# A change to a kernel

A Trainium2 kernel in Tile for eight cores. Each change is traced through the code before it is run; then its result is given, and at the end why.

## The reference

~~~python
import jax, jax.numpy as jnp
from jax import lax
import numpy as np
D_MODEL = 1024
BATCH = 1
SEQ = 1024
DEPTH = 1
N_META = 16
D_MIX = D_MODEL
HEAD_DIM = 64
D_ATTN = D_MIX // 2
N_ATTN_HEADS = D_ATTN // HEAD_DIM
D_CONV = D_MIX - D_ATTN
N_CONV_GROUPS = D_CONV // HEAD_DIM
CONV_WIDTH = 3
D_FF = 4 * D_MODEL
Q_BLOCK = 128
EPS = 1e-5
NEG_INF = -1e30
D_IN_PROJ = 3 * D_ATTN + N_ATTN_HEADS + 3 * D_CONV
kernel_name = "hymba_fox_shortconv_block"
def rms_norm(x, g):
    xf = x.astype(jnp.float32)
    y = xf * lax.rsqrt(jnp.mean(xf * xf, axis=-1, keepdims=True) + EPS)
    return (y * g.astype(jnp.float32)).astype(x.dtype)
def head_rms_norm(y, n_groups, g):
    b, l, c = y.shape
    yf = y.astype(jnp.float32).reshape(b, l, n_groups, c // n_groups)
    yf = yf * lax.rsqrt(jnp.mean(yf * yf, axis=-1, keepdims=True) + EPS)
    return (yf.reshape(b, l, c) * g.astype(jnp.float32)).astype(y.dtype)
def forgetting_attention(q, k, v, log_f):
    L = q.shape[1]
    cum = jnp.cumsum(log_f.astype(jnp.float32), axis=1).transpose(0, 2, 1)
    scale = HEAD_DIM ** -0.5
    n_blocks = (L - N_META) // Q_BLOCK
    bounds = [(0, N_META)] + [(N_META + i * Q_BLOCK, N_META + (i + 1) * Q_BLOCK)
                              for i in range(n_blocks)]
    outs = []
    for lo, hi in bounds:
        qb, kb, vb = q[:, lo:hi], k[:, :hi], v[:, :hi]
        s = jnp.einsum('bqhd,bkhd->bhqk', qb, kb,
                       preferred_element_type=jnp.float32) * scale
        decay = cum[:, :, lo:hi, None] - cum[:, :, None, :hi]
        causal = jnp.arange(hi)[None, :] <= jnp.arange(lo, hi)[:, None]
        s = jnp.where(causal, s + decay, NEG_INF)
        p = jax.nn.softmax(s, axis=-1)
        outs.append(jnp.einsum('bhqk,bkhd->bqhd', p.astype(vb.dtype), vb))
    return jnp.concatenate(outs, axis=1)
def causal_depthwise_conv(u, w):
    L = u.shape[1]
    up = jnp.pad(u, ((0, 0), (CONV_WIDTH - 1, 0), (0, 0)))
    y = w[0] * up[:, 0:L]
    for kk in range(1, CONV_WIDTH):
        y = y + w[kk] * up[:, kk:kk + L]
    return y
def setup_float32(seed: int = 0) -> dict:
    key = jax.random.key(0)
    ks = jax.random.split(key, 14)
    f32 = jnp.float32
    x = jax.random.normal(ks[0], (BATCH, SEQ, D_MODEL), f32)
    meta_tokens = jax.random.normal(ks[1], (N_META, D_MODEL), f32)
    norm_mix_g = 1.0 + 0.02 * jax.random.normal(ks[2], (DEPTH, D_MODEL), f32)
    w_in = jax.random.normal(ks[3], (DEPTH, D_MODEL, D_IN_PROJ), f32) * D_MODEL ** -0.5
    b_f = (jnp.linspace(1.0, 6.0, N_ATTN_HEADS, dtype=f32)[None, :]
           + 0.1 * jax.random.normal(ks[4], (DEPTH, N_ATTN_HEADS), f32))
    conv_w = jax.random.normal(ks[5], (DEPTH, CONV_WIDTH, D_CONV), f32) * CONV_WIDTH ** -0.5
    out_norm_g = 1.0 + 0.02 * jax.random.normal(ks[6], (DEPTH, D_MIX), f32)
    w_out = jax.random.normal(ks[7], (DEPTH, D_MIX, D_MODEL), f32) * D_MIX ** -0.5
    norm_mlp_g = 1.0 + 0.02 * jax.random.normal(ks[8], (DEPTH, D_MODEL), f32)
    w_ff1 = jax.random.normal(ks[9], (DEPTH, D_MODEL, D_FF), f32) * D_MODEL ** -0.5
    w_ff2 = jax.random.normal(ks[10], (DEPTH, D_FF, D_MODEL), f32) * D_FF ** -0.5
    final_norm_g = 1.0 + 0.02 * jax.random.normal(ks[11], (D_MODEL,), f32)
    return {"x": x, "meta_tokens": meta_tokens, "norm_mix_g": norm_mix_g, "w_in": w_in,
            "b_f": b_f, "conv_w": conv_w, "out_norm_g": out_norm_g, "w_out": w_out,
            "norm_mlp_g": norm_mlp_g, "w_ff1": w_ff1, "w_ff2": w_ff2,
            "final_norm_g": final_norm_g}
def reference_float32(x, meta_tokens, norm_mix_g, w_in, b_f, conv_w, out_norm_g, w_out,
              norm_mlp_g, w_ff1, w_ff2, final_norm_g):
    B = x.shape[0]
    meta = jnp.broadcast_to(meta_tokens.astype(x.dtype)[None], (B, N_META, D_MODEL))
    h = jnp.concatenate([meta, x], axis=1)
    L = h.shape[1]
    split_at = [D_ATTN, 2 * D_ATTN, 3 * D_ATTN, 3 * D_ATTN + N_ATTN_HEADS,
                3 * D_ATTN + N_ATTN_HEADS + D_CONV, 3 * D_ATTN + N_ATTN_HEADS + 2 * D_CONV]
    for layer in range(DEPTH):
        xn = rms_norm(h, norm_mix_g[layer])
        proj = jnp.einsum('bld,de->ble', xn, w_in[layer])
        q, k, v, f_logit, b_gate, c_gate, u = jnp.split(proj, split_at, axis=-1)
        log_f = jax.nn.log_sigmoid(f_logit.astype(jnp.float32) + b_f[layer].astype(jnp.float32))
        hs = (B, L, N_ATTN_HEADS, HEAD_DIM)
        y_attn = forgetting_attention(q.reshape(hs), k.reshape(hs), v.reshape(hs), log_f)
        y_attn = y_attn.reshape(B, L, D_ATTN)
        y_conv = b_gate * causal_depthwise_conv(c_gate * u, conv_w[layer].astype(u.dtype))
        y = jnp.concatenate([head_rms_norm(y_attn, N_ATTN_HEADS, out_norm_g[layer, :D_ATTN]),
                             head_rms_norm(y_conv, N_CONV_GROUPS, out_norm_g[layer, D_ATTN:])],
                            axis=-1)
        h = h + jnp.einsum('ble,ed->bld', y, w_out[layer])
        hn = rms_norm(h, norm_mlp_g[layer])
        a = jnp.square(jax.nn.relu(jnp.einsum('bld,df->blf', hn, w_ff1[layer])))
        h = h + jnp.einsum('blf,fd->bld', a, w_ff2[layer])
    h = rms_norm(h, final_norm_g)
    return h[:, N_META:]
_drawn_inputs = setup_float32
def setup_float32(seed=0):
    import zlib
    import numpy as np
    out = dict(_drawn_inputs(seed))
    spreads = {}
    factors = {'out_norm_g': 3.647, 'norm_mlp_g': 3.935, 'final_norm_g': 2.827}
    for name, (base, spread) in spreads.items():
        noise = np.random.default_rng([zlib.crc32(name.encode()), seed]).standard_normal(out[name].shape)
        drawn = base * np.exp(spread * noise) if base else spread * noise
        out[name] = __import__('jax').numpy.asarray(drawn.astype(out[name].dtype))
    for name, factor in factors.items():
        out[name] = (out[name] * factor).astype(out[name].dtype)
    return out
def setup_inputs():
    return {k: jnp.asarray(v).astype(jnp.bfloat16) for k, v in setup_float32(0).items()}
def reference(**inputs):
    out = reference_float32(**{k: v.astype(jnp.float32) for k, v in inputs.items()})
    return jax.tree.map(lambda v: v.astype(jnp.bfloat16), out)
~~~

## The kernel

This version passes the check below. Parts that the changes do not touch are left out, as marked.

~~~python
from contextlib import ExitStack
import concourse.bass as bass
from concourse import mybir
from concourse.libnrt import PhysicalAddress, get_dma_mask_from_physical, logical_to_physical_core_id
BF = mybir.dt.bfloat16
F32 = mybir.dt.float32
ALU = mybir.AluOpType
ACTF = mybir.ActivationFunctionType
AX = mybir.AxisListType
NC = 8
RG = [list(range(NC))]
D = 1024
L = 1040
NM = 16
S = 1024
EPS = 1e-5
NEG = -1e30
def input_shard_spec():
    return {}
def kernel(tc, ins, outs):
    nc = tc.nc
    x, meta = ins["x"], ins["meta_tokens"]
# ... lines 23 to 25 left out
    V, A, T, G, SY = nc.vector, nc.scalar, nc.tensor, nc.gpsimd, nc.sync
    pid = SY.partition_id()
    with (
        tc.manual_schedule(),
        tc.tile_pool(name="const", bufs=1) as cp,
        tc.tile_pool(name="psS", bufs=2, space=bass.MemoryType.PSUM) as pS,
        tc.tile_pool(name="psM", bufs=2, space=bass.MemoryType.PSUM) as pM,
        tc.tile_pool(name="psB", bufs=4, space=bass.MemoryType.PSUM) as pB,
        tc.tile_pool(name="wts", bufs=1) as wp,
        tc.tile_pool(name="mid", bufs=1) as mp,
    ):
        def pss(shape, dt=F32):
            return pS.tile(shape, dt, name="pss", tag="S")
        def psm(shape, dt=F32):
            return pM.tile(shape, dt, name="psm", tag="M")
        def psb(shape, dt=F32):
            return pB.tile(shape, dt, name="psb", tag="B")
        warm = cp.tile([128, 512], BF, name="warm")
        V.memset(warm[:], 1.0)
        epsf = cp.tile([128, 1], F32, name="epsf")
        V.memset(epsf[:], EPS)
        def rsq(o, i, scale, bias):
            A.activation(o, i, ACTF.Ln, scale=scale, bias=bias)
            A.activation(o, o, ACTF.Exp, scale=-0.5)
        A.preload_act_table_set("natural_log_exp_and_others")
        w1s = wp.tile([128, 8, 4096], BF, name="w1s")
        w2s = wp.tile([128, 16, 1024], BF, name="w2s")
        qT = mp.tile([128, S], BF, name="qT")
        kT = mp.tile([128, L], BF, name="kT")
        cS = mp.tile([128, L], BF, name="cS")
        cu = mp.tile([128, L], BF, name="cu")
        bS = mp.tile([128, S], BF, name="bS")
        vS = mp.tile([128, 9, 65], BF, name="vS")
        yT = [mp.tile([128, 512], BF, name=f"yT{h}") for h in range(2)]
        yall = [mp.tile([128, 8, 64], BF, name=f"yall{h}") for h in range(2)]
        xres = [mp.tile([128, 512], BF, name=f"xres{h}") for h in range(2)]
        hb = [mp.tile([128, 512], BF, name=f"hb{h}") for h in range(2)]
        h1 = [mp.tile([128, 512], F32, name=f"h1{h}") for h in range(2)]
        hnT = [mp.tile([128, 8, 64], BF, name=f"hnT{h}") for h in range(2)]
        gfin = mp.tile([128, 512], BF, name="gfin")
        gfinq = mp.tile([128, 256], BF, name="gfinq")
        aT = mp.tile([128, 32, 128], BF, name="aT")
        gmix = cp.tile([128, 8], BF, name="gmix")
        gmlp = cp.tile([128, 8], BF, name="gmlp")
        gout = cp.tile([128, 1], BF, name="gout")
        bfb = cp.tile([128, 8], BF, name="bfb")
        cw = cp.tile([128, 3], BF, name="cw")
        wf = cp.tile([128, 8, 8], BF, name="wf")
        with (
            tc.tile_pool(name="early", bufs=1) as ep,
            tc.tile_pool(name="work", bufs=2) as kp,
            ExitStack() as stack,
        ):
            xTc = [ep.tile([128, 8, 256], BF, name=f"xT{c}") for c in range(4)]
            win = ep.tile([128, 8, 3, 128], BF, name="win")
            x0 = ep.tile([128, D], BF, name="x0")
            xm = ep.tile([16, D], BF, name="xm")
            xo = ep.tile([128, 8, 128], BF, name="xo")
            xmT = ep.tile([128, 8, 16], BF, name="xmT")
            vT = ep.tile([64, L], BF, name="vT")
            xn = [ep.tile([128, D], BF, name=f"xn{m}") for m in range(2)]
            wo = ep.tile([128, 8, 1024], BF, name="wo")
            def after(d, prev):
                tc.add_manual_dep(d.ins, prev.ins.name,
                                  mybir.DependencyInfo(mybir.DependencyClass.Sync, mybir.DependencyReason.DATA),
                                  reason="pace")
            wi = w_in[0].rearrange("(k p) e -> p k e", p=128)
            A.dma_start(out=gmix[:], in_=ins["norm_mix_g"][0].rearrange("(k p) -> p k", p=128))
            A.dma_start(out=xm[:], in_=meta[:, :])
            A.dma_start(out=bfb[:], in_=ins["b_f"][0:1, :].partition_broadcast(128).rearrange("p a b -> p (a b)"))
            SY.dma_start(out=x0[:], in_=x[0, bass.ds(pid * 128, 128), :])
            SY.dma_start(out=wf[:], in_=wi[:, :, 1536:1544])
            def load_win(s, b):
                return SY.dma_start(out=win[:, :, s, 64 * b:64 * b + 64], in_=wi[:, :, bass.ds(pid * 64 + 512 * s + 1544 * b, 64)])
            for s, b in ((0, 0), (0, 1), (1, 0), (1, 1), (2, 0)):
                load_win(s, b)
            queue = []
            def weights(out, in_):
                d = SY.dma_start(out=out, in_=in_)
                if len(queue) >= 4:
                    after(d, queue[-4])
                queue.append(d)
                return d
            w1r = w1[0].rearrange("(k p) f -> p k f", p=128)
            w2r = w2[0].rearrange("(k p) f -> p k f", p=128)
            def later_loads(trigger):
                d = load_win(2, 1)
                after(d, trigger)
                d = SY.dma_start(out=cw[64:128, :], in_=ins["conv_w"][0, :, bass.ds(pid * 64, 64)].rearrange("a p -> p a"))
                og = ins["out_norm_g"][0].rearrange("(p a) -> p a", a=1)
                SY.dma_start(out=gout[0:64, :], in_=og[bass.ds(pid * 64, 64), :])
                SY.dma_start(out=gout[64:128, :], in_=og[bass.ds(pid * 64 + 512, 64), :])
                wo_r = w_out[0].rearrange("(h c p) n -> h p c n", h=2, p=64)
                for c in range(0, 8, 2):
                    for b in range(2):
                        weights(wo[64 * b:64 * b + 64, c:c + 2, :], wo_r[b][:, c:c + 2, :])
                SY.dma_start(out=gmlp[:], in_=ins["norm_mlp_g"][0].rearrange("(k p) -> p k", p=128))
                for b in range(2):
                    SY.dma_start(out=xres[0][64 * b:64 * b + 64, :], in_=x[0, bass.ds(pid * 64, 64), 512 * b:512 * b + 512])
                for q in range(4):
                    SY.dma_start(out=xres[1][32 * q:32 * q + 32, :].rearrange("t (u d) -> t u d", u=2),
                                 in_=x[0, bass.ds(pid * 64 + 512, 64), 256 * q:256 * q + 256].rearrange("(u t) d -> t u d", u=2))
                gf = ins["final_norm_g"].rearrange("(a d) -> a d", a=1)
                for b in range(2):
                    SY.dma_start(out=gfin[64 * b:64 * b + 64, :],
                                 in_=gf[:, 512 * b:512 * b + 512].partition_broadcast(64).rearrange("p a d -> p (a d)"))
                for q in range(4):
                    SY.dma_start(out=gfinq[32 * q:32 * q + 32, :],
                                 in_=gf[:, 256 * q:256 * q + 256].partition_broadcast(32).rearrange("p a d -> p (a d)"))
                for f0 in range(0, 4096, 512):
                    for k in range(0, 8, 2):
                        weights(w1s[:, k:k + 2, f0:f0 + 512], w1r[:, k:k + 2, f0:f0 + 512])
                for j in range(16):
                    weights(w2s[:, j:j + 1, :], w2r[:, j:j + 1, :])
            ident = cp.tile([128, 128], BF, name="ident")
            G.memset(ident[:], 0.0)
            G.affine_select(out=ident[:], in_=ident[:], compare_op=ALU.not_equal, fill=1.0,
                            base=0, pattern=[[-1, 128]], channel_multiplier=1)
            z = cp.tile([128, 2, 8], F32, name="z")
# ... lines 145 to 149 left out
            tri = cp.tile([128, 128], F32, name="tri")
# ... lines 151 to 153 left out
            onesf = cp.tile([128, 128], F32, name="onesf")
            G.memset(onesf[:], 1.0)
            gmixf = cp.tile([128, 8], F32, name="gmixf")
            V.tensor_copy(gmixf[:], gmix[:])
            bff = cp.tile([128, 8], F32, name="bff")
            V.tensor_copy(bff[:], bfb[:])
            pref = cp.tile([128, 9], F32, name="pref")
            V.memset(pref[:, 0:1], 0.0)
            zr = mp.tile([128, 8, 2], F32, name="zr")
            cc = stack.enter_context(tc.collective(
                replica_groups=RG, sems=7,
                shared_outs=[t[:] for t in xTc] + [zr[:], yall[0][:], yall[1][:]]))
            def warm_up(n):
                pw = psb([128, 512])
                for _ in range(n):
                    T.matmul(pw[:], lhsT=warm[:, 0:128], rhs=warm[:], start=True, stop=True)
            ss = [kp.tile([128, 2], F32, name=f"ss{m}") for m in range(2)]
            rs = [kp.tile([128, 1], F32, name=f"rs{m}") for m in range(2)]
            rows = [(x0, 128), (xm, 16)]
            def squares(m):
                src, n = rows[m]
                ja = kp.tile([128, 512], BF, name=f"ja{m}", tag="jk")
                jv = kp.tile([128, 512], BF, name=f"jv{m}", tag="jk")
                A.activation(ja[:n, :], src[:n, 0:512], ACTF.Square, accum_out=ss[m][:n, 0:1])
                V.scalar_tensor_tensor(jv[:n, :], src[:n, 512:1024], 1.0, src[:n, 512:1024],
                                       op0=ALU.mult, op1=ALU.mult, accum_out=ss[m][:n, 1:2])
            def inv_rms(m):
                src, n = rows[m]
                V.tensor_tensor(rs[m][:n, :], ss[m][:n, 0:1], ss[m][:n, 1:2], op=ALU.add)
                rsq(rs[m][:n, :], rs[m][:n, :], 1.0 / D, epsf[:n, :])
            warm_up(13)
            squares(1)
            squares(0)
            inv_rms(0)
            for h in range(2):
                V.tensor_scalar(xn[0][:, 512 * h:512 * h + 512], x0[:, 512 * h:512 * h + 512], rs[0][:, 0:1], None, op0=ALU.mult)
            triggers = []
            for h in range(2):
                tp = psm([128, 4, 128], BF)
                for k in range(4):
                    T.transpose(tp[:, k, :], xn[0][:, 512 * h + 128 * k:512 * h + 128 * k + 128], ident[:])
                V.tensor_tensor(xo[:, 4 * h:4 * h + 2, :], tp[:, 0:2, :],
                                gmixf[:, 4 * h:4 * h + 2].unsqueeze(2).broadcast_to([128, 2, 128]), op=ALU.mult)
                for k in range(2, 4):
                    A.activation(xo[:, 4 * h + k, :], tp[:, k, :], ACTF.Copy, scale=gmixf[:, 4 * h + k:4 * h + k + 1])
            for c in range(4):
                inc = cc.remote_dma_broadcast_einops(
                    xTc[c][:], xo[:, 2 * c:2 * c + 2, :].rearrange("p k t -> p (k t)"),
                    remote_sem=cc.sems[c], repeat="R p f -> S p R f")
                triggers.append(cc.last_trigger)
            warm_up(10)
            inv_rms(1)
            V.tensor_scalar(xn[1][:16, :], xm[:, :], rs[1][:16, 0:1], None, op0=ALU.mult)
            tpm = psm([128, 8, 16], BF)
            for k in range(8):
                T.transpose(tpm[:, k, :], xn[1][:16, 128 * k:128 * k + 128], ident[:16, :16])
            V.tensor_tensor(xmT[:], tpm[:], gmixf[:].unsqueeze(2).broadcast_to([128, 8, 16]), op=ALU.mult)
            later_loads(triggers[1])
            pf = psm([128, 2, 8])
            for k in range(8):
                T.matmul(pf[:, 0, :], lhsT=xo[:, k, :], rhs=wf[:, k, :], start=k == 0, stop=k == 7)
            warm_up(2)
            for k in range(8):
                T.matmul(pf[:16, 1, :], lhsT=xmT[:, k, :], rhs=wf[:, k, :], start=k == 0, stop=k == 7)
            V.tensor_tensor(z[:, 0, :], pf[:, 0, :], bff[:], op=ALU.add)
            V.tensor_tensor(z[:16, 1, :], pf[:16, 1, :], bff[:16, :], op=ALU.add)
            ab = cp.tile([128, 2, 8], F32, name="ab")
            A.activation(ab[:], z[:], ACTF.Abs)
            A.activation(ab[:], ab[:], ACTF.Exp, scale=-1.0)
            A.activation(ab[:], ab[:], ACTF.Ln, bias=1.0)
            V.tensor_scalar(z[:], z[:], -1.0, 0.0, op0=ALU.mult, op1=ALU.max)
            nl = cp.tile([128, 8, 2], F32, name="nl")
            V.tensor_tensor(nl[:].rearrange("p s t -> p t s"), z[:], ab[:], op=ALU.add)
            incz = cc.remote_dma_broadcast_einops(zr[:], nl[:].rearrange("p s t -> p (s t)"),
                                                  remote_sem=cc.sems[4], rearrange="R p (S t) -> S p R t")
            for c in range(4):
                cc.wait_inc(cc.sems[c], inc, acquire=[xTc[c][:]])
            cc.wait_inc(cc.sems[4], incz, acquire=[zr[:]])
            maskq = cp.tile([128, 128], BF, name="maskq")
            G.memset(maskq[:], 0.0)
            G.affine_select(out=maskq[:], in_=maskq[:], compare_op=ALU.is_ge, fill=NEG,
                            base=0, pattern=[[-1, 128]], channel_multiplier=1)
            maskk = cp.tile([128, 128], BF, name="maskk")
# ... lines 237 to 240 left out
            onesb = cp.tile([128, 64], BF, name="onesb")
            G.memset(onesb[:], 1.0)
            sqs = cp.tile([128, 1], F32, name="sqs")
            G.memset(sqs[:], 0.125)
            G.memset(sqs[64:65, :], EPS ** 0.5)
            nbias = cp.tile([128, 1], F32, name="nbias")
            G.memset(nbias[:], 0.0)
            G.memset(nbias[64:128, :], EPS)
            pairm = cp.tile([128, 128], F32, name="pairm")
# ... lines 250 to 253 left out
            quadm = cp.tile([128, 128], F32, name="quadm")
            G.memset(quadm[:], 0.0)
            for b in range(-96, 97, 32):
                G.affine_select(out=quadm[:], in_=quadm[:], compare_op=ALU.not_equal, fill=1.0,
                                base=b, pattern=[[-1, 128]], channel_multiplier=1)
            cwf = cp.tile([128, 3], F32, name="cwf")
            G.tensor_copy(cwf[64:128, :], cw[64:128, :])
            goutf = cp.tile([128, 1], F32, name="goutf")
            G.tensor_copy(goutf[:], gout[:])
            gmlpf = cp.tile([128, 8], F32, name="gmlpf")
            G.tensor_copy(gmlpf[:], gmlp[:])
            acc = [[psb([128, 512]) for h in range(2)] for s in range(2)] + [[pss([128, 512]) for h in range(2)]]
            def proj(c, s, h):
                for k in range(2):
                    T.matmul(acc[s][h][:].rearrange("p (r t) -> p r t", r=4), lhsT=win[:, 2 * c + k, s, :],
                             rhs=xTc[c][:, 4 * h:4 * h + 4, 128 * k:128 * k + 128],
                             start=c + k == 0, stop=c == 3 and k == 1)
            def proj_qk(c):
                for s in range(2):
                    for h in range(2):
                        proj(c, s, h)
            proj_qk(0)
            def proj_meta(ss):
                pmt = psm([128, 3, 16])
                for s in ss:
                    for k in range(8):
                        T.matmul(pmt[:, s, :], lhsT=win[:, k, s, :], rhs=xmT[:, k, :], start=k == 0, stop=k == 7)
                return pmt
            pmt = proj_meta([1])
            A.activation(kT[0:64, 0:16], pmt[0:64, 1, :], ACTF.Copy)
            V.tensor_copy(cS[64:128, 0:16], pmt[64:128, 1, :])
            proj_qk(1)
            proj_qk(2)
            nlf = cp.tile([128, 9], F32, name="nlf")
            V.tensor_copy(nlf[:, 0:1], zr[:, 0, 1:2])
            V.tensor_copy(nlf[:, 1:9], zr[:, :, 0])
            V.tensor_tensor_scan(pref[:, 1:9], onesf[:, 0:8], nlf[:, 0:8], 0.0, op0=ALU.mult, op1=ALU.add)
            pc = psm([128, 9])
            T.matmul(pc[:], lhsT=tri[:], rhs=nlf[:], start=True, stop=False)
            T.matmul(pc[:], lhsT=onesf[:], rhs=pref[:], start=False, stop=True)
            cum = cp.tile([128, 9], F32, name="cum")
            V.tensor_copy(cum[:], pc[:])
            csp = cp.tile([128, 9, 3], BF, name="csp")
# ... lines 297 to 318 left out
            nmx = cp.tile([128, 8, 3], F32, name="nmx")
            msp = cp.tile([128, 8], BF, name="msp")
            def neg_max(o, i):
                V.tensor_reduce(o, i, axis=AX.X, op=ALU.max, negate=True)
            def meta_max(h):
                pmm = psm([128, 4, 16])
                for i in range(4):
                    q0 = 512 * h + 128 * i
                    T.matmul(pmm[:, i, :], lhsT=qT[:, q0:q0 + 128], rhs=kT[:, 0:16], start=True, stop=True)
                neg_max(nmx[:, 4 * h:4 * h + 4, 1], pmm[:])
            def row_max(i):
                q = qT[:, 128 * i:128 * i + 128]
                nk = 128 * (i + 1)
                for lo in range(0, nk, 512):
                    ps = psm([128, 512]) if i < 4 else psb([128, 512])
                    n = min(512, nk - lo)
                    diag = lo + n == nk
                    T.matmul(ps[:, :n], lhsT=q, rhs=kT[:, 16 + lo:16 + lo + n], start=True, stop=not diag)
                    if diag:
                        T.matmul(ps[:, n - 128:n], lhsT=ident[:], rhs=maskq[:], start=False, stop=True)
                    neg_max(nmx[:, i, 0:1] if lo == 0 else nmx[:, i, 2:3], ps[:, :n])
            def max_join(h):
                V.tensor_reduce(msp[:, 4 * h:4 * h + 4], nmx[:, 4 * h:4 * h + 4, 0:2 + h], axis=AX.X, op=ALU.min)
            def max_rows(h):
                pt = psm([128, 512])
                for i in range(4):
                    T.matmul(pt[96:97, 128 * i:128 * i + 128], lhsT=msp[:, 4 * h + i:4 * h + i + 1], rhs=ident[:], start=True, stop=True)
                A.activation(qT[96:97, 512 * h:512 * h + 512], pt[96:97, :], ACTF.Copy)
            def v_tokens(h):
                pv = psm([128, 5, 64], BF)
                if h == 0:
                    T.transpose(pv[0:16, 0, :], vT[0:64, 0:16], ident[0:64, 0:64])
                for j in range(4):
                    c0 = 16 + 512 * h + 128 * j
                    T.transpose(pv[:, 1 + j, :], vT[0:64, c0:c0 + 128], ident[0:64, 0:64])
                if h == 0:
                    V.tensor_copy(vS[0:16, 0, 0:64], pv[0:16, 0, :])
                V.tensor_copy(vS[:, 1 + 4 * h:5 + 4 * h, 0:64], pv[:, 1:5, :])
            cs = slice(64, 128)
            t1 = [kp.tile([128, 512], BF, name=f"t1c{h}", bufs=1) for h in range(2)]
            t1g = [kp.tile([128, 512], F32, name=f"t1g{h}", bufs=1) for h in range(2)]
            t2c = [kp.tile([128, 512], BF, name=f"t2c{h}", bufs=1) for h in range(2)]
            def conv_vec(h, part):
                lo, t = 512 * h, t1[h][cs, :]
                if part == 0:
                    V.tensor_scalar(t, cu[cs, lo + 14:lo + 526], cwf[cs, 0:1], None, op0=ALU.mult)
                    V.scalar_tensor_tensor(t, cu[cs, lo + 15:lo + 527], cwf[cs, 1:2], t, op0=ALU.mult, op1=ALU.add)
                else:
                    V.scalar_tensor_tensor(t, cu[cs, lo + 16:lo + 528], cwf[cs, 2:3], t, op0=ALU.mult, op1=ALU.add)
                    V.tensor_tensor(t, t, bS[cs, lo:lo + 512], op=ALU.mult)
            def conv_sq(h):
                A.activation(t2c[h][cs, :], t1[h][cs, :], ACTF.Square, scale=0.125)
                G.tensor_scalar(t1g[h][cs, :], t1[h][cs, :], goutf[cs, 0:1], None, op0=ALU.mult)
            class Attend:
                def __init__(self, h):
                    self.h, self.q, self.n, self.p = h, 512 * h, 4 * h + 5, {}
                def geo(self, j):
                    if j == 0:
                        return 16, self.q, 0
                    return 128, max(self.q, 128 * (j - 1)), 16 + 128 * (j - 1)
                def s(self, j):
                    nk, q0, k0 = self.geo(j)
                    n = self.q + 512 - q0
                    diag = j > 4 * self.h
                    ps = psb([128, 512])
                    T.matmul(ps[:nk, :n], lhsT=kT[:, k0:k0 + nk], rhs=qT[:, q0:q0 + n], start=True, stop=not diag)
                    if diag:
                        T.matmul(ps[:, 0:128], lhsT=ident[:], rhs=maskk[:], start=False, stop=True)
                    p = kp.tile([128, 512], BF, name="p", bufs=3)
                    A.activation(p[:nk, :n], ps[:nk, :n], ACTF.Exp)
                    self.p[j] = p
                def pv(self, j):
                    if j == 0:
                        self.o = pss([65, 512])
                    nk, q0, _ = self.geo(j)
                    T.matmul(self.o[:, q0 - self.q:], lhsT=vS[:nk, j, :], rhs=self.p[j][:nk, :self.q + 512 - q0],
                             start=j == 0, stop=j == self.n - 1)
                def sq(self):
                    self.t2 = kp.tile([128, 512], BF, name="t2", tag="jk")
                    A.activation(self.t2[0:65, :], self.o[:], ACTF.Square, scale=sqs[0:65, 0:1])
                def norm_mm(self):
                    h = self.h
                    self.pn = pn = psm([128, 512])
                    T.matmul(pn[cs, :], lhsT=onesb[cs, :], rhs=t2c[h][cs, :], start=True, stop=True)
                    T.matmul(pn[0:64, :], lhsT=onesb[0:65, :], rhs=self.t2[0:65, :], start=True, stop=True)
                def norm(self):
                    h = self.h
                    rr = kp.tile([128, 512], F32, name="rr")
                    rsq(rr[:], self.pn[:], 1.0, nbias[:])
                    G.tensor_tensor(yT[h][cs, :], t1g[h][cs, :], rr[cs, :], op=ALU.mult)
                    V.scalar_tensor_tensor(yT[h][0:64, :], self.o[0:64, :], goutf[0:64, 0:1], rr[0:64, :], op0=ALU.mult, op1=ALU.mult)
            def share(h):
                inc = cc.remote_dma_broadcast_einops(yall[h][:], yT[h][:], remote_sem=cc.sems[5 + h],
                                                     rearrange="R p (S t) -> S p R t")
                cc.wait_inc(cc.sems[5 + h], inc, acquire=[yall[h][:]])
            rms = {}
            class OutProj:
                def __init__(self, h):
                    self.h = h
# ... lines 418 to 434 left out
                def turn(self):
# ... lines 436 to 442 left out
                    for i in range(2):
                        for s in (2 * i, 2 * i + 1):
                            T.transpose(tp[:, s, :], hb[self.h][:, 128 * s:128 * s + 128], ident[:])
                        if self.h == 0:
                            V.tensor_tensor(hv[:, 2 * i:2 * i + 2], tp[:, 2 * i:2 * i + 2, :].rearrange("p s (b t) -> p s b t", b=2),
                                            gv[:, 2 * i:2 * i + 2].unsqueeze(3).broadcast_to([128, 2, 2, 64]), op=ALU.mult)
                        else:
                            V.tensor_tensor(hv[:, i], tp[:, 2 * i:2 * i + 2, :].rearrange("p s (q t) -> p s q t", q=4),
                                            gv.unsqueeze(3).broadcast_to([128, 2, 4, 32]), op=ALU.mult)
                def sq(self):
                    h = self.h
                    V.tensor_tensor(h1[h][:], self.o[:], xres[h][:], op=ALU.add)
                    hj = kp.tile([128, 512], BF, name="hj", tag="jk")
                    self.s1 = kp.tile([128, 2], F32, name="s1")
                    for u in range(2):
                        c = slice(256 * u, 256 * u + 256)
                        A.activation(hj[:, c], h1[h][:, c], ACTF.Square, accum_out=self.s1[:, u:u + 1])
                def scale(self):
                    h = self.h
                    pp = psm([128, 2])
                    if h == 0:
                        for u in range(2):
                            T.matmul(pp[:, 0:1], lhsT=pairm[:], rhs=self.s1[:, u:u + 1], start=u == 0, stop=u == 1)
                    else:
                        T.matmul(pp[:], lhsT=quadm[:], rhs=self.s1[:], start=True, stop=True)
                    r = rms[h] = mp.tile([128, 2], F32, name=f"r1{h}")
                    A.activation(r[:, 0:1 + h], pp[:, 0:1 + h], ACTF.Ln, scale=1.0 / D, bias=epsf[:])
                    A.activation(r[:, 0:1 + h], r[:, 0:1 + h], ACTF.Exp, scale=-1.0)
            class Ff1:
                def __init__(self, h):
                    self.h = h
                def mm(self, g, fs=range(8)):
                    if 0 in fs:
                        self.p = pss([128, 8, 64])
                    for f in fs:
                        for k in range(8):
                            f0 = 1024 * g + 128 * f
                            T.matmul(self.p[:, f, :], lhsT=w1s[:, k, f0:f0 + 128], rhs=hnT[self.h][:, k, :], start=k == 0, stop=k == 7)
                    if 7 in fs:
                        r = kp.tile([128, 8, 64], F32, name="r", tag="rr")
                        A.activation(r[:], self.p[:], ACTF.Relu)
                        V.tensor_tensor(aT[:, 8 * g:8 * g + 8, 64 * self.h:64 * self.h + 64], self.p[:], r[:], op=ALU.mult)
            def evac_k(h):
                V.tensor_copy(kT[0:64, 16 + 512 * h:528 + 512 * h], acc[1][h][0:64, :])
# ... lines 487 to 596 left out
        with tc.tile_pool(name="late", bufs=1, reuse_waits="tile") as lp, tc.tile_pool(name="lwork", bufs=2) as kp:
            w2b = lp.tile([128, 16, 1024], BF, name="w2b")
# ... lines 599 to 601 left out
            every = [lp.tile([128, 8, n], BF, name=f"every{i}") for i, n in enumerate(width)]
            for i in range(3):
                G.memset(every[i][:], 0.0)
            def w2f(f):
                return w2s[:, f, :] if f < 16 else w2b[:, f - 16, :]
            f2 = [psb([128, n]) for n in width]
            def ff2(i, f):
                if i == 0:
                    for b in range(2):
                        T.matmul(f2[0][64 * b:64 * b + 64, :], lhsT=aT[:, f, 0:64],
                                 rhs=w2f(f)[:, 512 * b:512 * b + 512], start=f == 0, stop=f == 31)
                else:
                    t0 = 32 + 32 * i
                    for q in range(4):
                        T.matmul(f2[i][32 * q:32 * q + 32, :], lhsT=aT[:, f, t0:t0 + 32],
                                 rhs=w2f(f)[:, 256 * q:256 * q + 256], start=f == 0, stop=f == 31, tile_position=(0, 32 * q))
            with tc.collective(replica_groups=RG, sems=3, shared_outs=[e[:] for e in every]) as cc:
                s2, h2, fins = {}, {}, {}
                def squares2(i):
                    n = width[i]
                    h2[i] = kp.tile([128, n], F32, name=f"h2{i}")
                    s2[i] = kp.tile([128, 2], F32, name="s2")
                    hj = kp.tile([128, n], BF, name=f"hj2{i}")
                    hs = h1[0] if i == 0 else h1[1][:, 256 * (i - 1):256 * i]
                    rm = rms[0][:, 0:1] if i == 0 else rms[1][:, i - 1:i]
                    for j in range(2):
                        c = slice(n // 2 * j, n // 2 * (j + 1))
                        V.scalar_tensor_tensor(h2[i][:, c], f2[i][:, c], rm, hs[:, c], op0=ALU.mult, op1=ALU.add)
                        A.activation(hj[:, c], h2[i][:, c], ACTF.Square, accum_out=s2[i][:, j:j + 1])
                def finish(i):
                    pp = psm([128, 1])
                    for j in range(2):
                        T.matmul(pp[:], lhsT=quadm[:] if i else pairm[:], rhs=s2[i][:, j:j + 1], start=j == 0, stop=j == 1)
                    r2 = kp.tile([128, 1], F32, name="r2")
                    rsq(r2[:], pp[:], 1.0 / D, epsf[:])
                    fins[i] = kp.tile([128, width[i]], BF, name=f"fin{i}")
                    V.scalar_tensor_tensor(fins[i][:], h2[i][:], r2[:, 0:1], gfinq[:] if i else gfin[:], op0=ALU.mult, op1=ALU.mult)
                def gather(i):
                    for arm in tc.SwitchCoreId([mybir.EngineType.Pool], n=512):
                        rank, first = arm.logical % NC, arm.logical - arm.logical % NC
                        phys = [logical_to_physical_core_id(first + r, arm.node_id_4, trn_type="TRN2") for r in range(NC)]
                        to = PhysicalAddress.from_phys(phys[0])
                        if rank == 0 and i == 0:
                            cc.wait_entry_barrier(synchronizes=[e[:] for e in every])
                        total = sum(get_dma_mask_from_physical(p, phys[0]).bit_count() for p in phys)
                        cc.remote_dma(every[i][:, rank, :], fins[i][:], remote_sem=cc.sems[i], pid=to.pnc,
                                      routing_id=to.rid, dma_engine_mask=get_dma_mask_from_physical(phys[rank], phys[0]))
                        if rank == 0:
                            cc.wait_inc(cc.sems[i], total, acquire=[every[i][:]])
                def store(i):
                    if i == 0:
                        for b in range(2):
                            o = out[0, 0:512, 512 * b:512 * b + 512]
                            SY.dma_start(out=o.rearrange("(r t) d -> t r d", t=64), in_=every[0][64 * b:64 * b + 64, :, :])
                    else:
                        for q in range(4):
                            o = out[0, 512:1024, 256 * q:256 * q + 256].rearrange("(r u t) d -> u t r d", u=2, t=32)[i - 1]
                            (A if q % 2 else SY).dma_start(out=o, in_=every[i][32 * q:32 * q + 32, :, :])
                for j in range(24):
                    ff2(0, j)
                for j in range(24):
                    ff2(1, j)
                for j in range(24, 32):
                    ff2(0, j)
                squares2(0)
                for j in range(24, 32):
                    ff2(1, j)
                finish(0)
                squares2(1)
                for j in range(16):
                    ff2(2, j)
                finish(1)
                for j in range(16, 32):
                    ff2(2, j)
                squares2(2)
                finish(2)
# ... lines 678 to 681 left out
~~~

## The check

Each version is built for the chip and then run in the instruction-level simulator with its race detector on. The run must end, and the outputs must be finite and agree with the reference within bounds. A version can fail by a data race, a semaphore race, a deadlock, NaN or inf, wrong values, a read of memory that it has not written, or a refusal by the build. The simulator fills memory that was never written with NaN and refuses most reads of bytes that still belong to an earlier tile. Tile gives a tile its slot at its first write; tiles of one tag take their slots in the order in which the code first writes them, while other ready work may be reordered; a deadlock over slots is found when the kernel is built.

## Change 1, to the kernel above

~~~diff
--- before.py
+++ after.py
@@ -76,7 +76,8 @@
             tc.tile_pool(name="work", bufs=2) as kp,
             ExitStack() as stack,
         ):
-            xTc = [ep.tile([128, 8, 256], BF, name=f"xT{c}") for c in range(4)]
+            chunk = ((0, 1), (1, 3), (3, 5), (5, 8))
+            xTc = [ep.tile([128, 8, 128 * (b - a)], BF, name=f"xT{c}") for c, (a, b) in enumerate(chunk)]
             win = ep.tile([128, 8, 3, 128], BF, name="win")
             x0 = ep.tile([128, D], BF, name="x0")
             xm = ep.tile([16, D], BF, name="xm")
@@ -93,7 +94,8 @@
             A.dma_start(out=gmix[:], in_=ins["norm_mix_g"][0].rearrange("(k p) -> p k", p=128))
             A.dma_start(out=xm[:], in_=meta[:, :])
             A.dma_start(out=bfb[:], in_=ins["b_f"][0:1, :].partition_broadcast(128).rearrange("p a b -> p (a b)"))
-            SY.dma_start(out=x0[:], in_=x[0, bass.ds(pid * 128, 128), :])
+            for h in range(2):
+                SY.dma_start(out=x0[:, 512 * h:512 * h + 512], in_=x[0, bass.ds(pid * 128, 128), 512 * h:512 * h + 512])
             SY.dma_start(out=wf[:], in_=wi[:, :, 1536:1544])
             def load_win(s, b):
                 return SY.dma_start(out=win[:, :, s, 64 * b:64 * b + 64], in_=wi[:, :, bass.ds(pid * 64 + 512 * s + 1544 * b, 64)])
@@ -115,26 +117,29 @@
                 og = ins["out_norm_g"][0].rearrange("(p a) -> p a", a=1)
                 SY.dma_start(out=gout[0:64, :], in_=og[bass.ds(pid * 64, 64), :])
                 SY.dma_start(out=gout[64:128, :], in_=og[bass.ds(pid * 64 + 512, 64), :])
+                gf = ins["final_norm_g"].rearrange("(a d) -> a d", a=1)
+                small = [(gmlp[:], ins["norm_mlp_g"][0].rearrange("(k p) -> p k", p=128))]
+                for b in range(2):
+                    small.append((xres[0][64 * b:64 * b + 64, :], x[0, bass.ds(pid * 64, 64), 512 * b:512 * b + 512]))
+                for q in range(4):
+                    small.append((xres[1][32 * q:32 * q + 32, :].rearrange("t (u d) -> t u d", u=2),
+                                  x[0, bass.ds(pid * 64 + 512, 64), 256 * q:256 * q + 256].rearrange("(u t) d -> t u d", u=2)))
+                for b in range(2):
+                    small.append((gfin[64 * b:64 * b + 64, :],
+                                  gf[:, 512 * b:512 * b + 512].partition_broadcast(64).rearrange("p a d -> p (a d)")))
+                for q in range(4):
+                    small.append((gfinq[32 * q:32 * q + 32, :],
+                                  gf[:, 256 * q:256 * q + 256].partition_broadcast(32).rearrange("p a d -> p (a d)")))
                 wo_r = w_out[0].rearrange("(h c p) n -> h p c n", h=2, p=64)
                 for c in range(0, 8, 2):
                     for b in range(2):
                         weights(wo[64 * b:64 * b + 64, c:c + 2, :], wo_r[b][:, c:c + 2, :])
-                SY.dma_start(out=gmlp[:], in_=ins["norm_mlp_g"][0].rearrange("(k p) -> p k", p=128))
-                for b in range(2):
-                    SY.dma_start(out=xres[0][64 * b:64 * b + 64, :], in_=x[0, bass.ds(pid * 64, 64), 512 * b:512 * b + 512])
-                for q in range(4):
-                    SY.dma_start(out=xres[1][32 * q:32 * q + 32, :].rearrange("t (u d) -> t u d", u=2),
-                                 in_=x[0, bass.ds(pid * 64 + 512, 64), 256 * q:256 * q + 256].rearrange("(u t) d -> t u d", u=2))
-                gf = ins["final_norm_g"].rearrange("(a d) -> a d", a=1)
-                for b in range(2):
-                    SY.dma_start(out=gfin[64 * b:64 * b + 64, :],
-                                 in_=gf[:, 512 * b:512 * b + 512].partition_broadcast(64).rearrange("p a d -> p (a d)"))
-                for q in range(4):
-                    SY.dma_start(out=gfinq[32 * q:32 * q + 32, :],
-                                 in_=gf[:, 256 * q:256 * q + 256].partition_broadcast(32).rearrange("p a d -> p (a d)"))
                 for f0 in range(0, 4096, 512):
                     for k in range(0, 8, 2):
                         weights(w1s[:, k:k + 2, f0:f0 + 512], w1r[:, k:k + 2, f0:f0 + 512])
+                        if small:
+                            o, i = small.pop(0)
+                            SY.dma_start(out=o, in_=i)
                 for j in range(16):
                     weights(w2s[:, j:j + 1, :], w2r[:, j:j + 1, :])
             ident = cp.tile([128, 128], BF, name="ident")
@@ -167,41 +172,56 @@
                 pw = psb([128, 512])
                 for _ in range(n):
                     T.matmul(pw[:], lhsT=warm[:, 0:128], rhs=warm[:], start=True, stop=True)
-            ss = [kp.tile([128, 2], F32, name=f"ss{m}") for m in range(2)]
+            ss = [kp.tile([128, 4], F32, name=f"ss{m}") for m in range(2)]
             rs = [kp.tile([128, 1], F32, name=f"rs{m}") for m in range(2)]
             rows = [(x0, 128), (xm, 16)]
             def squares(m):
                 src, n = rows[m]
-                ja = kp.tile([128, 512], BF, name=f"ja{m}", tag="jk")
-                jv = kp.tile([128, 512], BF, name=f"jv{m}", tag="jk")
-                A.activation(ja[:n, :], src[:n, 0:512], ACTF.Square, accum_out=ss[m][:n, 0:1])
-                V.scalar_tensor_tensor(jv[:n, :], src[:n, 512:1024], 1.0, src[:n, 512:1024],
-                                       op0=ALU.mult, op1=ALU.mult, accum_out=ss[m][:n, 1:2])
+                for h in range(2):
+                    ja = kp.tile([128, 256], BF, name=f"ja{m}{h}", tag="jk")
+                    jv = kp.tile([128, 256], BF, name=f"jv{m}{h}", tag="jk")
+                    a, b = src[:n, 512 * h:512 * h + 256], src[:n, 512 * h + 256:512 * h + 512]
+                    A.activation(ja[:n, :], a, ACTF.Square, accum_out=ss[m][:n, 2 * h:2 * h + 1])
+                    V.scalar_tensor_tensor(jv[:n, :], b, 1.0, b, op0=ALU.mult, op1=ALU.mult,
+                                           accum_out=ss[m][:n, 2 * h + 1:2 * h + 2])
             def inv_rms(m):
                 src, n = rows[m]
-                V.tensor_tensor(rs[m][:n, :], ss[m][:n, 0:1], ss[m][:n, 1:2], op=ALU.add)
+                V.tensor_reduce(rs[m][:n, :], ss[m][:n, :], axis=AX.X, op=ALU.add)
                 rsq(rs[m][:n, :], rs[m][:n, :], 1.0 / D, epsf[:n, :])
-            warm_up(13)
+            def scaled(a, b):
+                V.tensor_scalar(xn[0][:, a:b], x0[:, a:b], rs[0][:, 0:1], None, op0=ALU.mult)
+            tps = {}
+            def turned(k):
+                if k % 4 == 0:
+                    tps[k // 4] = psm([128, 4, 128], BF)
+                T.transpose(tps[k // 4][:, k % 4, :], xn[0][:, 128 * k:128 * k + 128], ident[:])
+            def gained(k):
+                if k in (1, 4, 7):
+                    A.activation(xo[:, k, :], tps[k // 4][:, k % 4, :], ACTF.Copy, scale=gmixf[:, k:k + 1])
+                else:
+                    V.tensor_scalar(xo[:, k, :], tps[k // 4][:, k % 4, :], gmixf[:, k:k + 1], None, op0=ALU.mult)
+            warm_up(12)
             squares(1)
             squares(0)
             inv_rms(0)
-            for h in range(2):
-                V.tensor_scalar(xn[0][:, 512 * h:512 * h + 512], x0[:, 512 * h:512 * h + 512], rs[0][:, 0:1], None, op0=ALU.mult)
-            triggers = []
-            for h in range(2):
-                tp = psm([128, 4, 128], BF)
-                for k in range(4):
-                    T.transpose(tp[:, k, :], xn[0][:, 512 * h + 128 * k:512 * h + 128 * k + 128], ident[:])
-                V.tensor_tensor(xo[:, 4 * h:4 * h + 2, :], tp[:, 0:2, :],
-                                gmixf[:, 4 * h:4 * h + 2].unsqueeze(2).broadcast_to([128, 2, 128]), op=ALU.mult)
-                for k in range(2, 4):
-                    A.activation(xo[:, 4 * h + k, :], tp[:, k, :], ACTF.Copy, scale=gmixf[:, 4 * h + k:4 * h + k + 1])
-            for c in range(4):
-                inc = cc.remote_dma_broadcast_einops(
-                    xTc[c][:], xo[:, 2 * c:2 * c + 2, :].rearrange("p k t -> p (k t)"),
-                    remote_sem=cc.sems[c], repeat="R p f -> S p R f")
+            scaled(0, 128)
+            scaled(128, 512)
+            for k in range(4):
+                turned(k)
+            gained(0)
+            gained(1)
+            scaled(512, 1024)
+            for k in range(4, 8):
+                turned(k)
+            for k in range(2, 8):
+                gained(k)
+            triggers, incs = [], []
+            for c, (a, b) in enumerate(chunk):
+                incs.append(cc.remote_dma_broadcast_einops(
+                    xTc[c][:], xo[:, a:b, :].rearrange("p k t -> p (k t)"),
+                    remote_sem=cc.sems[c], repeat="R p f -> S p R f"))
                 triggers.append(cc.last_trigger)
-            warm_up(10)
+            warm_up(8)
             inv_rms(1)
             V.tensor_scalar(xn[1][:16, :], xm[:, :], rs[1][:16, 0:1], None, op0=ALU.mult)
             tpm = psm([128, 8, 16], BF)
@@ -212,7 +232,20 @@
             pf = psm([128, 2, 8])
             for k in range(8):
                 T.matmul(pf[:, 0, :], lhsT=xo[:, k, :], rhs=wf[:, k, :], start=k == 0, stop=k == 7)
-            warm_up(2)
+            acc = [[psb([128, 512]) for h in range(2)] for s in range(2)] + [[pss([128, 512]) for h in range(2)]]
+            def proj(c, s, h):
+                a, b = chunk[c]
+                for k in range(a, b):
+                    T.matmul(acc[s][h][:].rearrange("p (r t) -> p r t", r=4), lhsT=win[:, k, s, :],
+                             rhs=xTc[c][:, 4 * h:4 * h + 4, 128 * (k - a):128 * (k - a) + 128],
+                             start=k == 0, stop=k == 7)
+            def proj_qk(c):
+                for s in range(2):
+                    for h in range(2):
+                        proj(c, s, h)
+            for c in range(4):
+                cc.wait_inc(cc.sems[c], incs[c], acquire=[xTc[c][:]])
+            proj_qk(0)
             for k in range(8):
                 T.matmul(pf[:16, 1, :], lhsT=xmT[:, k, :], rhs=wf[:, k, :], start=k == 0, stop=k == 7)
             V.tensor_tensor(z[:, 0, :], pf[:, 0, :], bff[:], op=ALU.add)
@@ -226,8 +259,6 @@
             V.tensor_tensor(nl[:].rearrange("p s t -> p t s"), z[:], ab[:], op=ALU.add)
             incz = cc.remote_dma_broadcast_einops(zr[:], nl[:].rearrange("p s t -> p (s t)"),
                                                   remote_sem=cc.sems[4], rearrange="R p (S t) -> S p R t")
-            for c in range(4):
-                cc.wait_inc(cc.sems[c], inc, acquire=[xTc[c][:]])
             cc.wait_inc(cc.sems[4], incz, acquire=[zr[:]])
             maskq = cp.tile([128, 128], BF, name="maskq")
             G.memset(maskq[:], 0.0)
@@ -262,17 +293,7 @@
             G.tensor_copy(goutf[:], gout[:])
             gmlpf = cp.tile([128, 8], F32, name="gmlpf")
             G.tensor_copy(gmlpf[:], gmlp[:])
-            acc = [[psb([128, 512]) for h in range(2)] for s in range(2)] + [[pss([128, 512]) for h in range(2)]]
-            def proj(c, s, h):
-                for k in range(2):
-                    T.matmul(acc[s][h][:].rearrange("p (r t) -> p r t", r=4), lhsT=win[:, 2 * c + k, s, :],
-                             rhs=xTc[c][:, 4 * h:4 * h + 4, 128 * k:128 * k + 128],
-                             start=c + k == 0, stop=c == 3 and k == 1)
-            def proj_qk(c):
-                for s in range(2):
-                    for h in range(2):
-                        proj(c, s, h)
-            proj_qk(0)
+            proj_qk(1)
             def proj_meta(ss):
                 pmt = psm([128, 3, 16])
                 for s in ss:
@@ -282,7 +303,6 @@
             pmt = proj_meta([1])
             A.activation(kT[0:64, 0:16], pmt[0:64, 1, :], ACTF.Copy)
             V.tensor_copy(cS[64:128, 0:16], pmt[64:128, 1, :])
-            proj_qk(1)
             proj_qk(2)
             nlf = cp.tile([128, 9], F32, name="nlf")
             V.tensor_copy(nlf[:, 0:1], zr[:, 0, 1:2])
@@ -454,15 +474,14 @@
                     V.tensor_tensor(h1[h][:], self.o[:], xres[h][:], op=ALU.add)
                     hj = kp.tile([128, 512], BF, name="hj", tag="jk")
                     self.s1 = kp.tile([128, 2], F32, name="s1")
-                    for u in range(2):
-                        c = slice(256 * u, 256 * u + 256)
+                    for u in range(1 + h):
+                        c = slice(256 * u, 256 * u + 512 // (1 + h))
                         A.activation(hj[:, c], h1[h][:, c], ACTF.Square, accum_out=self.s1[:, u:u + 1])
                 def scale(self):
                     h = self.h
                     pp = psm([128, 2])
                     if h == 0:
-                        for u in range(2):
-                            T.matmul(pp[:, 0:1], lhsT=pairm[:], rhs=self.s1[:, u:u + 1], start=u == 0, stop=u == 1)
+                        T.matmul(pp[:, 0:1], lhsT=pairm[:], rhs=self.s1[:, 0:1], start=True, stop=True)
                     else:
                         T.matmul(pp[:], lhsT=quadm[:], rhs=self.s1[:], start=True, stop=True)
                     r = rms[h] = mp.tile([128, 2], F32, name=f"r1{h}")
@@ -620,18 +639,15 @@
                 def squares2(i):
                     n = width[i]
                     h2[i] = kp.tile([128, n], F32, name=f"h2{i}")
-                    s2[i] = kp.tile([128, 2], F32, name="s2")
+                    s2[i] = kp.tile([128, 1], F32, name="s2")
                     hj = kp.tile([128, n], BF, name=f"hj2{i}")
-                    hs = h1[0] if i == 0 else h1[1][:, 256 * (i - 1):256 * i]
+                    hs = h1[0][:] if i == 0 else h1[1][:, 256 * (i - 1):256 * i]
                     rm = rms[0][:, 0:1] if i == 0 else rms[1][:, i - 1:i]
-                    for j in range(2):
-                        c = slice(n // 2 * j, n // 2 * (j + 1))
-                        V.scalar_tensor_tensor(h2[i][:, c], f2[i][:, c], rm, hs[:, c], op0=ALU.mult, op1=ALU.add)
-                        A.activation(hj[:, c], h2[i][:, c], ACTF.Square, accum_out=s2[i][:, j:j + 1])
+                    V.scalar_tensor_tensor(h2[i][:], f2[i][:], rm, hs, op0=ALU.mult, op1=ALU.add)
+                    A.activation(hj[:], h2[i][:], ACTF.Square, accum_out=s2[i][:])
                 def finish(i):
                     pp = psm([128, 1])
-                    for j in range(2):
-                        T.matmul(pp[:], lhsT=quadm[:] if i else pairm[:], rhs=s2[i][:, j:j + 1], start=j == 0, stop=j == 1)
+                    T.matmul(pp[:], lhsT=quadm[:] if i else pairm[:], rhs=s2[i][:], start=True, stop=True)
                     r2 = kp.tile([128, 1], F32, name="r2")
                     rsq(r2[:], pp[:], 1.0 / D, epsf[:])
                     fins[i] = kp.tile([128, width[i]], BF, name=f"fin{i}")
@@ -657,16 +673,14 @@
                         for q in range(4):
                             o = out[0, 512:1024, 256 * q:256 * q + 256].rearrange("(r u t) d -> u t r d", u=2, t=32)[i - 1]
                             (A if q % 2 else SY).dma_start(out=o, in_=every[i][32 * q:32 * q + 32, :, :])
-                for j in range(24):
-                    ff2(0, j)
-                for j in range(24):
-                    ff2(1, j)
-                for j in range(24, 32):
+                for j in range(32):
                     ff2(0, j)
                 squares2(0)
-                for j in range(24, 32):
+                for j in range(16):
                     ff2(1, j)
                 finish(0)
+                for j in range(16, 32):
+                    ff2(1, j)
                 squares2(1)
                 for j in range(16):
                     ff2(2, j)
~~~

### Trace

1. Inventory, in diff order.
 - xTc: four tiles of 1, 2, 2, 3 k-blocks, replacing four of 2.
 - x0: loaded in two column halves.
 - `later_loads`: 13 small SY loads move between the w1s loads.
 - ss widens to 4 columns; tag jk gets 8 tiles of 256 columns instead of 4 of 512; `inv_rms` reduces.
 - `scaled`/`turned`/`gained` replace the xn/xo loops (tag M); `incs` replaces `inc`; warm-ups shrink (tag B).
 - acc and `proj` move up; `proj_qk(0)` sits inside the two pf groups; the four `wait_inc` move ahead of it; `proj_qk(1)` moves before `proj_meta`.
 - `OutProj.sq`/`scale`: one column for h=0.
 - `squares2`/`finish`: s2 has one column; the ff2 loops are reordered.

2. Chunk shapes. `chunk = ((0, 1), (1, 3), (3, 5), (5, 8))` gives f = 128, 256, 256, 384, so tiles take 8·f·2 = 2048, 4096, 4096, 6144 bytes per partition, 16384 in all, as before. The source `xo[:, a:b, :]` flattened has 128(b-a) columns, equal to the last dim of the destination. Chunk 3: source k = 5, 6, 7, f = 384. The shapes agree.

3. Do the reads of `proj` match? At c=0, k=0: `win[:, 0, s, :]`, xTc[0] columns 0:128, start true. At c=1: k=1 reads 0:128 and k=2 reads 128:256. At c=3: k=5, 6, 7 read 0:128, 128:256, 256:384, stop at k=7. Over c=0..3, k runs 0..7 once. Each rhs is [128, 4, 128] against a 512-column output, one bank. Start is set once per acc tile, and each acc tile has its own bank, so no group clears the bits of another. The calls for chunk 3 and s=2 are in left-out lines; the number of chunks and the signature are unchanged, so c in 0..3 stays valid.

4. Does each semaphore wait for its own amount? `incs.append(...)` per c, then `cc.wait_inc(cc.sems[c], incs[c], ...)`. Even if the count depended on size, each chunk uses its own. sems[4] keeps `incz`, and sems[5 + h] use a local `inc` in `share`. No printed line reads the removed outer `inc`.

5. The waits now precede the z broadcast. Can cores wait on each other in a ring? Every core triggers its four chunk sends before its first `wait_inc`. Those sends need xo, which needs only x0, gmix, ident and rs[0], all local. So all chunk sends leave before any core blocks, and then z is computed and sent. `proj_qk(0)` on PE holds back `pf[:16, 1, :]`, but it waits only for xTc[0] and for win s=0,1, loaded at the start. `share` already runs a send after an earlier wait. No ring.

6. Tag B has four slots. Tiles in first-write order: pw of `warm_up(12)`, pw of `warm_up(8)`, then acc[0][0], acc[0][1], acc[1][0], acc[1][1]. The two pw have no access after their matmuls, so acc takes the two unused slots and then theirs. Does anything ask for a B tile between the new first write of acc and the old one? `warm_up(2)` was the one candidate and is removed; the rest of that stretch is z work and masks on Pool. acc[2] uses tag S and takes its slot at its first write. No slot deadlock.

7. Tag M has two slots: tps[0], tps[1], tpm, pf, then pmt. `turned(4)` makes tps[1]; `gained(2)` and `gained(3)` still read tps[0] later, but both tiles fit. tpm waits for `gained(3)`, pf for `gained(7)`; both precede in code. pmt follows tpm, whose reader is the xmT product. Clear.

8. Can ACT and DVE collide in a bank of tps? `gained(0)` is DVE and `gained(1)` is ACT on the same bank, and the Trainium skill's PSUM page says two such reads collide. Tile serializes any same-bank pair of different engines within one tensor, and these instructions carry no hand-made synchronisation. The PE writes of tps[1] go to another bank. Likewise acc and pf are in different banks.

9. pf: the group for column block 0 ends (`stop=k == 7`) before `proj_qk(0)`. The later start on `pf[:16, 1, :]` clears bits in quadrant 0 only, not data, so block 0 stays right. The z adds read after both.

10. Are xn and xo complete? `scaled(0,128)` and `(128,512)` precede `turned(0..3)`; `scaled(512,1024)` precedes `turned(4..7)`. `gained` runs for 0, 1, then 2..7: eight blocks, ACT for 1, 4, 7. The factor is `gmixf[:, k:k+1]` fp32, a [P,1] scalar; DVE has one PSUM tensor input. Legal and complete before the sends.

11. squares: per h, ACT takes 512h..+256 and DVE the next 256, into columns 2h and 2h+1. m=0 fills columns 0, 1, 2, 3 over all 1024 elements; m=1 does so on 16 rows and the reduction reads `[:n, :]`. Output and ss are fp32. Tag jk alternates ACT and DVE tiles over two slots, each used by one instruction, so it drains. The x0 halves cover 0:1024 and are emitted earlier.

12. Small loads: 1+2+4+2+4 = 13 entries; the w1s loop makes 8·4 = 32 trips and pops one each for the first 13, so all are issued inside `later_loads`. That call comes before `G.tensor_copy(gmlpf[:], gmlp[:])` and before xres and gfin reads in code, so the dependencies are seen. Slices are built eagerly, so rebinding q and b is harmless. Could Pool waiting for gmlp block the SY queue? SY's pacing waits on its own earlier loads and on triggers[1], which is sent before. No cycle.

13. `OutProj.sq`: h=0 gives u=0, slice 0:512, column 0. h=1 gives 0:256 and 256:512. Is the unwritten column 1 for h=0 read? `scale` for h=0 uses `self.s1[:, 0:1]`, one matmul with start and stop, and r reads `pp[:, 0:1]`. Not read in any printed line.

14. squares2: f2[i], hs and h2[i] all have n columns (h1[0] 512; h1[1] halves 256, with gfinq agreeing). The PSUM operand is one of two tensors. ACT fills s2[i], and finish reads that column once. s2 rotates over two slots: s2[2] reuses s2[0]'s after `finish(0)`, earlier in code.

15. ff2 loops: f2[0] j 0..31; f2[1] 0..15 then 16..31; f2[2] likewise. Each sees f=0 first and f=31 last, before its squares2. The three f2 tiles are separate banks, so squares2(0) reads one while PE writes another. w2b is consumed sooner by j≥16; its loads are partly in left-out lines, but the order between a load and a later read is a tracked dependency and costs time only. finish(1) comes after squares2(1).

16. Forecast. No fault emerged. The riskiest new access is the chunked read `xTc[c][:, ..., 128 * (k - a):...]` ahead of the z exchange; `cc.wait_inc(cc.sems[c], incs[c], acquire=[xTc[c][:]])` before `proj_qk(0)` closes it. The remaining doubt lies in left-out callers. A pass is expected.

Verdict before the run: it passes the check (chance of passing: 90 in 100).

### Result

The version passed the check.

## Why change 1 passed

A near version produced NaN or inf:

~~~text
concourse.bass_interp.WorkerFailure: Worker process crashed during simulation: 1 (exit code 1), 2 (exit code 1), 3 (exit code 1), 4 (exit code 1), 5 (exit code 1), 6 (exit code 1), 7 (exit code 1), 8 (exit code 1)
Worker 1 raised bass_rust.NonfiniteError: psm_249 has 16384 nan elements, 100%
(The other workers' errors are in this exception's `raised`, and on stderr.)
~~~

From that version to this one:

~~~diff
--- before.py
+++ after.py
@@ -207,9 +207,11 @@
             scaled(0, 128)
             scaled(128, 512)
-            for k in range(8):
+            for k in range(4):
                 turned(k)
             gained(0)
             gained(1)
             scaled(512, 1024)
+            for k in range(4, 8):
+                turned(k)
             for k in range(2, 8):
                 gained(k)
~~~

The easiest place to break was the split of the transposes around the three `scaled` calls. `turned(k)` transposes `xn[0][:, 128 * k:128 * k + 128]`, and those columns exist only after the `scaled` call that covers them. In this version `scaled(0, 128)` and `scaled(128, 512)` precede `for k in range(4)`, and `scaled(512, 1024)` precedes `for k in range(4, 8)`, so each block is written before it is turned.

The near version ran `for k in range(8)` before `scaled(512, 1024)`. Tile takes a read's dependency from the writes traced before it, so `turned(4)` to `turned(7)` read columns 512 to 1023 of `xn[0]` with no earlier writer, and the simulator's fill there is NaN. The message fits: `psm_249` has 16384 nan elements, 100%, which is 128 × 128, one transposed block. It is likely the block of `turned(4)`, the first to read unwritten columns; the message does not name the instruction. The order rule comes from the code and from how Tile tracks accesses, the NaN from the simulator's fill.

The earlier chunk waits are safe too: `cc.wait_inc` without `block_collective` executes nothing here, and this core's later reads and writes of `xTc[c]` wait for the count.

On a chip. No chip run of this version is shown, and a pass in the simulator leaves that open.

The trace in hindsight. The forecast was right. Step 10 decided it: it checks that each `scaled` call precedes the `turned` calls that read its columns, the very order the near version broke. Step 16, though, named the chunked read as riskiest.

Step 5 is false in "before any core blocks": `cc.wait_inc` blocks no core here; it makes this core's later reads and writes of `xTc[c]` wait for the count. Its conclusion of no ring stands, since the chunk sends need only local data, and the z send, whose `pf[:16, 1, :]` stands behind `proj_qk(0)` on PE, needs no more from the peers than chunk 0.

Step 8 rests on Tile's same-bank serialization, which the language of the code supplies. Step 3 leaves chunk 3 and s=2 to left-out callers, step 15 the w2b loads; the pass settles those for the simulator. Step 15 is also wrong that w2b is consumed sooner by j≥16: its first read, `ff2(0, 16)`, stands where it did, and only `ff2(0, 24)` to `ff2(0, 31)` move earlier.

To carry over. When a producer and its consumer loop are split into interleaved pieces, check for each index that the traced write of exactly those columns stands before the read, because Tile orders a read only after writes already traced.
